# A change to a kernel

A Trainium2 kernel in raw Bass for eight cores. Each change is traced through the code before it is run; then its result is given, and at the end why.

## The inputs

From the reference program:

~~~python
D_MODEL = 1024
BATCH = 8
SEQ = 2048
DEPTH = 1
DEC_BATCH = 16
DEC_SEQ = 32
CHUNK = 64
D_MIX = D_MODEL
D_CONV = D_MIX // 2
CONV_WIDTH = 31
CONV_BUF = CONV_WIDTH - 1
D_HGRN = D_MIX - D_CONV
HGRN_HEADS = 4
HGRN_DK = D_HGRN // HGRN_HEADS
HGRN_DV = D_HGRN // HGRN_HEADS
D_IN = 2 * D_CONV + 4 * D_HGRN
SPLITS = (D_CONV, 2 * D_CONV, 2 * D_CONV + D_HGRN, 2 * D_CONV + 2 * D_HGRN, 2 * D_CONV + 3 * D_HGRN)
N_MEM = 256
MEM_HEADS = 4
MEM_HEAD_DIM = D_MODEL // MEM_HEADS
D_FF = 2816
EPS = 1e-6
def setup_inputs(seed: int = 0) -> dict:
    key = jax.random.key(seed)
    ks = iter(jax.random.split(key, 40))
    def nrm(shape, scale):
        return jax.random.normal(next(ks), shape, jnp.float32) * scale
    def gain(shape):
        return 1.0 + nrm(shape, 0.02)
    return {
        'x_prompt': nrm((BATCH, SEQ, D_MODEL), 1.0),
        'x_sample': nrm((DEC_BATCH, DEC_SEQ, D_MODEL), 1.0),
        'mem_prompt': nrm((BATCH, N_MEM, D_MODEL), 1.0),
        'state_conv': nrm((DEPTH, DEC_BATCH, CONV_BUF, D_CONV), 0.5),
        'state_hgrn': nrm((DEPTH, DEC_BATCH, HGRN_HEADS, HGRN_DK, HGRN_DV), 0.5),
        'cache_mem_k': nrm((DEPTH, DEC_BATCH, N_MEM, MEM_HEADS, MEM_HEAD_DIM), 1.0),
        'cache_mem_v': nrm((DEPTH, DEC_BATCH, N_MEM, MEM_HEADS, MEM_HEAD_DIM), 1.0),
        'ffn1_norm': gain((DEPTH, D_MODEL)),
        'ffn1_w_gate': nrm((DEPTH, D_MODEL, D_FF), D_MODEL ** -0.5),
        'ffn1_w_up': nrm((DEPTH, D_MODEL, D_FF), D_MODEL ** -0.5),
        'ffn1_w_down': nrm((DEPTH, D_FF, D_MODEL), D_FF ** -0.5),
        'mix_norm': gain((DEPTH, D_MODEL)),
        'w_in': nrm((DEPTH, D_MODEL, D_IN), D_MODEL ** -0.5),
        'conv_dw': nrm((DEPTH, CONV_WIDTH, D_CONV), CONV_WIDTH ** -0.5),
        'conv_dw_b': nrm((DEPTH, D_CONV), 0.02),
        'conv_ln_g': gain((DEPTH, D_CONV)),
        'conv_ln_b': nrm((DEPTH, D_CONV), 0.02),
        'hgrn_lb': nrm((DEPTH + 1, D_HGRN), 0.1),
        'hgrn_norm': gain((DEPTH, HGRN_HEADS, HGRN_DV)),
        'w_out': nrm((DEPTH, D_MIX, D_MODEL), D_MIX ** -0.5),
        'mem_norm': gain((DEPTH, D_MODEL)),
        'mem_wk': nrm((DEPTH, D_MODEL, D_MODEL), D_MODEL ** -0.5),
        'mem_wv': nrm((DEPTH, D_MODEL, D_MODEL), D_MODEL ** -0.5),
        'xattn_norm': gain((DEPTH, D_MODEL)),
        'xattn_wq': nrm((DEPTH, D_MODEL, D_MODEL), D_MODEL ** -0.5),
        'xattn_wo': nrm((DEPTH, D_MODEL, D_MODEL), D_MODEL ** -0.5),
        'ffn2_norm': gain((DEPTH, D_MODEL)),
        'ffn2_w_gate': nrm((DEPTH, D_MODEL, D_FF), D_MODEL ** -0.5),
        'ffn2_w_up': nrm((DEPTH, D_MODEL, D_FF), D_MODEL ** -0.5),
        'ffn2_w_down': nrm((DEPTH, D_FF, D_MODEL), D_FF ** -0.5),
        'final_norm': gain((D_MODEL,)),
    }
~~~

## The kernel

This version passes the check below. Parts that the changes do not touch are left out, as marked.

~~~python
import numpy as np
from contextlib import ExitStack
import concourse.bass as bass
import concourse.mybir as mybir
from concourse.bass_utils import run_bass_kernel_spmd
F32 = mybir.dt.float32
BF16 = mybir.dt.bfloat16
AF = mybir.ActivationFunctionType
ALU = mybir.AluOpType
AX = mybir.AxisListType
D = 1024
KC = 8
# ... lines 13 to 16 left out
T = NPR + 2 * NSM
NT = 17
# ... lines 19 to 24 left out
FT = [[0, 1, 2, 3], [4, 5, 6, 7], [8, 9, 10, 11], [12, 13, 14], [15, 16]]
# ... lines 26 to 31 left out
    def wait_ge(self, sem, v):
        if v > self.had.get(sem.name, 0):
            self.had[sem.name] = v
            self.e.wait_ge(sem, v)
def rows_of(t):
    return 128 if t < 16 else 64
def build_nc():
# ... lines 39 to 45 left out
    x_in = din("x_in", [T, D])
# ... lines 47 to 75 left out
    with ExitStack() as st:
# ... lines 77 to 84 left out
        xres = sb("xres", [128, NT, D], F32)
# ... lines 86 to 143 left out
        ustg = [ustg0] + [xres[:, t, :].bitcast(BF16).rearrange("p (c f n) -> p c f n", c=4, f=4) for t in (7, 11)]
# ... lines 145 to 154 left out
        win = [xres[:, 2 * i:2 * i + 2, :].rearrange("p a b -> p (a b)").bitcast(BF16).rearrange("p (k f) -> p k f", k=KC)
               for i in (0, 1, 2, 3)]
        wout = xres[:, 8:12, :].rearrange("p a b -> p (a b)").bitcast(BF16).rearrange("p (c f) -> p c f", c=KC)
        qk0 = xres[:, 12:14, :].rearrange("p a b -> p (a b)").bitcast(BF16)
        qd = [qk0[:, 0:2048].rearrange("p (h n) -> p h n", h=4), at(50176, "qd1", [128, 4, 512], BF16)]
        kd = [qk0[:, 2048:4096].rearrange("p (h n) -> p h n", h=4), at(54272, "kd1", [128, 4, 512], BF16)]
        xr = [xres[:, 14 + i, :] for i in range(3)]
# ... lines 162 to 206 left out
        l_idf = sem("l_idf"); l_xt = [sem(f"l_xt{i}") for i in range(4)]; l_x = [sem(f"l_x{i}") for i in range(5)]; l_gb = sem("l_gb")
        l_wga = sem("l_wga"); l_wua = sem("l_wua")
        l_wg = [sem(f"l_wg{i}") for i in range(2)]
# ... lines 210 to 217 left out
        l_wq = sem("l_wq"); l_wo = sem("l_wo"); l_kv0 = sem("l_kv0"); l_kvs = sem("l_kvs"); l_cvs = sem("l_cvs")
        l_x2 = [sem(f"l_x2{i}") for i in range(4)]
        t_kvo = [sem("t_kvo0"), sem("t_kvo1")]; t_kv = sem("t_kv")
        t_x1 = [sem(f"t_x1{i}") for i in range(5)]; t_xg = [sem("t_xg0"), sem("t_xg1")]
        t_cvo = sem("t_cvo"); t_x2 = sem("t_x2"); t_S = sem("t_S"); t_y = [sem(f"t_y{i}") for i in range(4)]
        s_sq = sem("s_sq"); s_mh = sem("s_mh"); s_ms = sem("s_ms"); s_rs = sem("s_rs")
        s_xn = sem("s_xn"); s_xT = sem("s_xT"); s_xTc = sem("s_xTc"); s_idb = sem("s_idb")
        s_pg = sem("s_pg"); s_pu = sem("s_pu"); s_pd = sem("s_pd"); s_sg = sem("s_sg"); s_h = sem("s_h"); s_xa = sem("s_xa")
        s_kvd = sem("s_kvd"); s_kve = sem("s_kve"); s_toep = sem("s_toep")
        s_cv = sem("s_cv"); s_cg = sem("s_cg"); s_tn = sem("s_tn"); s_cu = sem("s_cu"); s_cue = sem("s_cue")
        s_hz = sem("s_hz"); s_hp = sem("s_hp"); s_hc = sem("s_hc"); s_halo = sem("s_halo")
        s_cvu = sem("s_cvu"); s_acc = sem("s_acc"); s_bs = sem("s_bs"); s_bg = sem("s_bg"); s_lr = sem("s_lr")
        s_yh = sem("s_yh"); s_yT = sem("s_yT"); s_ymc = sem("s_ymc"); s_cop = sem("s_cop"); s_cvo = sem("s_cvo")
        s_lb = sem("s_lb"); s_fc = sem("s_fc"); s_wog = sem("s_wog"); s_SbS = sem("s_SbS")
        s_grp = sem("s_grp"); s_vc = sem("s_vc"); s_gt = sem("s_gt"); s_qs = sem("s_qs")
        s_tf = sem("s_tf"); s_f = sem("s_f"); s_lf = sem("s_lf"); s_gc = sem("s_gc")
        s_eg = sem("s_eg"); s_egn = sem("s_egn"); s_egl = sem("s_egl"); s_qd = sem("s_qd"); s_kd = sem("s_kd")
        s_kT = sem("s_kT"); s_kTc = sem("s_kTc"); s_AT = sem("s_AT"); s_ATm = sem("s_ATm"); s_P = sem("s_P")
        s_U = sem("s_U"); s_S = sem("s_S"); s_Sb = sem("s_Sb"); s_o = sem("s_o"); s_osq = sem("s_osq"); s_rso = sem("s_rso")
        s_yy = sem("s_yy"); s_hT = sem("s_hT"); s_hTc = sem("s_hTc"); s_res = sem("s_res")
        s_qc = sem("s_qc"); s_sc = sem("s_sc"); s_mx = sem("s_mx"); s_nmx = sem("s_nmx")
        s_ex = sem("s_ex"); s_rr = sem("s_rr"); s_Pn = sem("s_Pn"); s_pt = sem("s_pt"); s_PTc = sem("s_PTc")
        s_pv = sem("s_pv"); s_oT = sem("s_oT"); s_ares = sem("s_ares")
        s_y = sem("s_y")
        ITEMS = [(gi, b) for gi in range(len(FG)) for b in range(5)]
        NI = len(ITEMS)
        U = [0]
        DN = [0]
        for gi_, b_ in ITEMS:
            U.append(U[-1] + FG[gi_][1])
            DN.append(DN[-1] + 2 * len(FT[b_]))
        XA = DN[-1]
        UA = U[-1]
        KVS = {7: 0, 8: 1, 9: 2, 10: 3, 12: 4, 13: 5, 14: 6, 15: 7, 16: 8, 17: 9, 19: 10, 20: 11, 22: 12, 23: 13}
        TOEP = {17: [6], 18: [7], 19: [8], 20: [9], 21: [10], 22: [11], 23: [12],
                24: [0, 1], 25: [2, 3], 26: [4, 5], 27: [13, 14], 28: [15]}
        GSEQ = []
        for u_ in range(-7, 17):
            if 0 <= u_ + 3 <= 16:
                GSEQ += [("v", u_ + 3), ("g", u_ + 3)]
            if 0 <= u_ + 7 <= 19:
                GSEQ += [("q", u_ + 7), ("f", u_ + 7)]
            if u_ in (15, 16):
                GSEQ += [("aq", 4 * (u_ - 15) + c_) for c_ in range(4)]
            if 0 <= u_ <= 16:
                GSEQ += [("out", 2 * u_), ("out", 2 * u_ + 1)]
        QPLAN = {0: [(1, 0), (1, 1), (1, 2)], 1: [(1, 3), (1, 4), (1, 5)], 2: [(1, 6), (1, 7)]}
        for a_ in range(3, 15):
            b_ = 2 + (a_ - 3) // 4
            QPLAN[a_] = [(b_, 2 * ((a_ - 3) % 4)), (b_, 2 * ((a_ - 3) % 4) + 1)]
        for a_ in range(-1, 18):
            GSEQ += [("aq", 8 * b_ + c_) for b_, c_ in QPLAN.get(a_, [])]
            if 1 <= a_:
                GSEQ += [("wo", 2 * (a_ - 1)), ("wo", 2 * (a_ - 1) + 1)]
        GPOS = {kg: i for i, kg in enumerate(GSEQ)}
        def made(kind, m):
            return GPOS[(kind, m)] + 1
        ANORM = {-1: [6, 7], 1: [8, 9], 2: [10, 11], 3: [12], 4: [13], 5: [14], 6: [15], 7: [16]}
        def xg_h(i):
            hb = i // 4
            return (xgH[hb % 2], 512) if hb < 4 else (xgS, 64)
        def sp(e):
            w = Waits(e)
            def gain(n, src):
                w.wait_ge(s_xn, n)
                e.dma_start(out=gb[:], in_=src.partition_broadcast(128)).then_inc(l_gb, 16)
            e.dma_start(out=idf[:], in_=ident_d).then_inc(l_idf, 16)
            for t in range(4):
                e.dma_start(out=xres[:, t, :], in_=x_in[t * 128:(t + 1) * 128, :]).then_inc(l_xt[t], 16)
                if t == 0:
# ... lines 288 to 296 stand in the diff
            w.wait_ge(l_wd[1], 16)
            e.dma_start(out=memt[:], in_=mem_in.rearrange("(t p) d -> p t d", p=128)).then_inc(l_mem, 16)
            for tt, dd in ((lb2, lb2_d), (gn, gn_d)):
                e.dma_start(out=tt[:], in_=dd).then_inc(l_sm, 16)
            for tt, dd in ((clg, clg_d), (clb, clb_d)):
                e.dma_start(out=tt[:], in_=dd).then_inc(l_sm, 16)
            gain(NBMEM, n_mem)
            gain(NBMIX, n_mix)
            for s in range(4):
                mt, dh = s // 2, s % 2
                w.wait_ge(s_kve, s + 1)
                e.dma_start(out=mv_out[mt * 128:(mt + 1) * 128, dh * 512:(dh + 1) * 512], in_=kvo[s % 2][:]).then_inc(t_kvo[s % 2], 16)
            e.dma_start(out=v0d, in_=kb[:]).then_inc(t_kv, 16)
            for s in range(4, 8):
                mt, dh = (s - 4) // 2, s % 2
                w.wait_ge(s_kve, s + 1)
                e.dma_start(out=mk_out[mt * 128:(mt + 1) * 128, dh * 512:(dh + 1) * 512], in_=kvo[s % 2][:]).then_inc(t_kvo[s % 2], 16)
            for i in range(3):
                w.wait_ge(s_kve, 10 + 2 * i)
                e.dma_start(out=ktd[i], in_=ktst[:]).then_inc(t_kv, 16)
            for b in range(4):
                n0, n = FB[b]
                w.wait_ge(s_xa, DN[26 + b])
                e.dma_start(out=x1d[n0:n0 + n, :].rearrange("(t p) d -> p t d", p=128),
                            in_=xres[:, FT[b][0]:FT[b][-1] + 1, :]).then_inc(t_x1[b], 16)
            w.wait_ge(s_xa, XA)
            e.dma_start(out=x1d[1920:2048, :], in_=xres[:, 15, :]).then_inc(t_x1[4], 16)
            e.dma_start(out=x1d[2048:2112, :], in_=xres[0:64, 16, :]).then_inc(t_x1[4], 16)
            w.wait_ge(s_pd, XA)
            e.dma_start(out=cbB[:], in_=cb_d.partition_broadcast(128)).then_inc(l_ch, 16)
            w.wait_ge(s_hz, 2)
            for i in range(2):
                e.dma_start(out=hist[i][2:32, :], in_=st_conv[i]).then_inc(l_ch, 16)
            def xg_store(b):
                w.wait_ge(s_xTc, NBMIX + 4 * b + 4)
                e.dma_start(out=xnd[b], in_=xgC[b % 2][:]).then_inc(t_xg[b % 2], 16)
            def xg_load(b):
                w.wait_ge(t_xg[b % 2], 32)
                e.dma_start(out=xgH[b % 2][:], in_=xnd[b]).then_inc(l_xg[b % 2], 16)
            xg_store(0)
            for b in range(4):
                w.wait_ge(s_cu, 4 * b + 4)
                if b >= 2:
                    w.wait_ge(s_cvu, 4 * (b - 1))
                    w.wait_ge(s_halo, b)
                for p in range(4):
                    for cq in range(4):
                        e.dma_start(out=ubuf[b % 2][p * 32:(p + 1) * 32, cq::4, 8:136],
                                    in_=ustg[USTG[b]][cq * 32:(cq + 1) * 32, :, p, :]).then_inc(l_ub[b % 2], 16)
                if b < 3:
                    xg_store(b + 1)
                if b == 2:
                    w.wait_ge(s_toep, 16)
                    e.dma_start(out=tri64[:], in_=tri64_d).then_inc(l_tri, 16)
                    e.dma_start(out=tri32[:], in_=tri32_d).then_inc(l_tri, 16)
                    e.dma_start(out=rstS[:], in_=rst32_d).then_inc(l_rst, 16)
                    w.wait_ge(s_cg, 12)
                    xg_load(0)
                    gain(NBATT, n_xattn)
                    w.wait_ge(t_x1[4], 32)
                    w.wait_ge(t_x1[3], 16)
                    for h in range(3):
                        e.dma_start(out=xr[h], in_=w_out[512 + h * 128:640 + h * 128, :]).then_inc(l_wog[h], 16)
            w.wait_ge(s_cg, 20)
            e.dma_start(out=rstP[:], in_=rst64_d).then_inc(l_rst, 16)
            xg_load(1)
            w.wait_ge(s_cu, 20)
            for p in range(4):
                for cq in range(4):
# ... lines 366 to 369 left out
            def xr_load(t):
                e.dma_start(out=xr[(t + 1) % 3][0:rows_of(t), :],
                            in_=x1d[t * 128:t * 128 + rows_of(t), :]).then_inc(l_xr[(t + 1) % 3], 16)
# ... lines 373 to 382 left out
            def x2_load(b):
                e.dma_start(out=xres[:, 4 * b:4 * b + 4, :],
# ... lines 385 to 415 left out
            e.dma_start(out=xres[:, 12:14, :], in_=x2d[1536:1792, :].rearrange("(t p) d -> p t d", p=128)).then_inc(l_x2[3], 16)
# ... lines 417 to 423 left out
            for t in range(NT):
                w.wait_ge(s_y, t + 1)
                e.dma_start(out=y_out[t * 128:t * 128 + rows_of(t), :], in_=yb[t % 4][0:rows_of(t), :]).then_inc(t_y[t % 4], 16)
# ... lines 427 to 432 left out
        def pool(e):
# ... lines 434 to 440 left out
            def rstds(nb, t0, t1):
                for t in range(t0, t1):
                    rows = rows_of(t)
                    rstd_of_rows(nb + t, t, rows)
# ... lines 445 to 453 left out
            def ffn_first(p, views, part):
                _, wgs, wus, wds = ffn_mem[p][:4]
                wg_v, wu_v, wd_v = views
                if part == 0:
                    e.dma_start(out=wgs[0][:, :, 0:256], in_=wg_v[:, :, 0:256]).then_inc(l_wga, 16)
                    e.dma_start(out=wus[0][:, :, 0:256], in_=wu_v[:, :, 0:256]).then_inc(l_wua, 16)
                elif part == 1:
                    e.dma_start(out=wgs[0][:, :, 256:512], in_=wg_v[:, :, 256:512]).then_inc(l_wg[0], 16)
# ... lines 462 to 464 left out
            def ffn_group(p, views, gi):
# ... lines 466 to 471 left out
                e.dma_start(out=wgs[s][:, :, 0:gf * 128], in_=wg_v[:, :, f0 * 128:(f0 + gf) * 128]).then_inc(l_wg[s], 16)
# ... lines 473 to 482 left out
            w.wait_ge(l_wg[0], 16)
            ffn_first(0, v1, 2)
            rstds(NBF1, 4, 8)
            w.wait_ge(l_x[2], 16)
# ... lines 487 to 531 left out
            w.wait_ge(s_xn, NBMIX + 8)
# ... lines 533 to 538 left out
            w.wait_ge(s_xn, NBMIX + 12)
# ... lines 540 to 560 left out
            def o_root(t):
                rows = rows_of(t)
# ... lines 563 to 584 left out
                if u + 5 <= 19:
                    egl_copy(u + 5)
                if u == 14:
                    rstds(NBATT, 0, 4)
                if u == 16:
                    rstds(NBATT, 4, 8)
            w.wait_ge(s_yy, 17)
            w.wait_ge(s_o, 17)
            for i in range(2):
                e.dma_start(out=Vt[1 + i][:], in_=cv_in[i].rearrange("(t p) d -> p t d", p=128)).then_inc(l_cvs, 16)
            v2 = ffn_views(w2g, w2u, w2d)
            rstds(NBATT, 8, 17)
            w.wait_ge(s_grp, made("aq", 31))
            ffn_first(1, v2, 0)
            ffn_first(1, v2, 1)
            w.wait_ge(t_S, 48)
            w.wait_ge(s_ares, 2)
            ffn_first(1, v2, 2)
            rstds(NBF2, 0, 4)
            w.wait_ge(s_ares, 34)
            ffn_group(1, v2, 1)
            rstds(NBF2, 4, NT)
            for gi in range(2, 6):
                ffn_group(1, v2, gi)
            rstds(NBFIN, 0, NT)
        def pe(e):
            w = Waits(e)
            def norm_T(n, rows=128):
                w.wait_ge(s_idb, 1)
                w.wait_ge(s_xn, n + 1)
                w.wait_ge(s_xTc, n)
                for k in range(KC):
                    mm = e.transpose(out=BF[:, k * 128:k * 128 + rows], in_=xnb[n % 2][0:rows, k * 128:(k + 1) * 128],
                                     identity=idb[0:rows, 0:rows])
                mm.then_inc(s_xT, 1)
            def kv_step(s):
                w.wait_ge(s_xTc, NBMIX)
                w.wait_ge(s_kve, s)
                if s < 8:
                    w.wait_ge(l_wkv, 16 if s < 4 else 32)
                    mt, dh = (s % 4) // 2, s % 2
                    for k in range(KC):
                        mm = e.matmul(B0[:, :], lhsT=mnT[:, k, mt * 128:(mt + 1) * 128], rhs=wkv[:, k, dh * 512:(dh + 1) * 512],
                                      start=(k == 0), stop=(k == KC - 1))
                else:
                    if s >= 10:
                        w.wait_ge(l_ck, 16 * ((s - 10) // 2 + 1))
                    for k in range(KC):
                        mm = e.transpose(out=BF[:, k * 128:(k + 1) * 128], in_=kb[:, s % 2, k * 128:(k + 1) * 128], identity=idb[:])
                mm.then_inc(s_kvd, 1)
            def ffn(p):
                xnT, wgs, wus, wds, sg, hT = ffn_mem[p]
                nb = (NBF1, NBF2)[p]
                def gate_up(i):
                    gi, b = ITEMS[i]
                    gf = FG[gi][1]
                    s = gi % 2
                    n = FB[b][1]
                    nxt = FT[b + 1] if gi == 0 and b < 4 else []
                    k_w = 16 * (3 * p + gi // 2 + 1)
                    w.wait_ge(s_xTc, nb + FT[b][-1] + 1)
                    for fi in range(2 if p == 0 and i == 0 else 0, gf):
                        u = p * UA + U[i] + fi
                        if gi == 0 and fi < 2:
                            w.wait_ge(l_wga, 16 * (p + 1))
                        else:
                            w.wait_ge(l_wg[s], k_w)
                        w.wait_ge(s_sg, u - 1)
                        for k in range(KC):
                            mm = e.matmul(pg[u % 2][:, 0:n], lhsT=wgs[s][:, k, fi * 128:(fi + 1) * 128], rhs=xnT[b][:, k, :],
# ... lines 655 to 661 stand in the diff
                            w.wait_ge(l_wu[s], k_w)
                        w.wait_ge(s_h, u - 1)
                        for k in range(KC):
# ... lines 665 to 671 stand in the diff
                            norm_T(NBMIX + fi)
                def down(i):
                    gi, b = ITEMS[i]
                    gf = FG[gi][1]
                    s = gi % 2
                    d = p * XA + DN[i]
                    w.wait_ge(l_wd[s], 16 * (3 * p + gi // 2 + 1))
                    w.wait_ge(s_h, p * UA + U[i + 1])
                    for ti, t in enumerate(FT[b]):
                        rows = rows_of(t)
                        for dh in range(2):
                            w.wait_ge(s_xa, d - 2)
                            for fi in range(gf):
                                mm = e.matmul(pd[d % 3][0:rows, :], lhsT=hT[i % 2][:, fi, ti * 128:ti * 128 + rows],
                                              rhs=wds[s][:, fi, dh * 512:(dh + 1) * 512], start=(fi == 0), stop=(fi == gf - 1))
                            mm.then_inc(s_pd, 1)
                            d += 1
                def start_up():
                    for h in range(2):
                        c = 256 * h
                        for t in (2 * h, 2 * h + 1):
                            norm_T(NBF1 + t)
                        w.wait_ge(s_xTc, 2 * h + 2)
                        for fi in range(2):
                            w.wait_ge(l_wga, 16)
                            for k in range(KC):
                                mm = e.matmul(pg[fi][:, c:c + 256], lhsT=wgs[0][:, k, fi * 128:(fi + 1) * 128],
                                              rhs=xnT[0][:, k, c:c + 256], start=(k == 0), stop=(k == KC - 1))
                            if h == 1:
                                mm.then_inc(s_pg, 1)
                            w.wait_ge(l_wua, 16)
                            for k in range(KC):
                                mm = e.matmul(pu[fi][:, c:c + 256], lhsT=wus[0][:, k, fi * 128:(fi + 1) * 128],
                                              rhs=xnT[0][:, k, c:c + 256], start=(k == 0), stop=(k == KC - 1))
                            if h == 1:
                                mm.then_inc(s_pu, 1)
                if p == 0:
                    start_up()
                gate_up(0)
                for i in range(NI):
                    if i + 1 < NI:
                        gate_up(i + 1)
                    down(i)
                    if p == 0 and i in (5, 6):
                        norm_T(NBMEM + i - 5)
                    if p == 0 and i in KVS:
                        kv_step(KVS[i])
            def y_T(b, cc):
                w.wait_ge(s_yh, 4 * b + 4)
                w.wait_ge(s_ymc, 4 * b + cc)
                w.wait_ge(s_hc, 2)
                for p in range(4):
                    mm = e.matmul(B7[:, :].rearrange("q (n f) -> q f n", f=4)[:, p, :], lhsT=yh[:, p, cc * 128:(cc + 1) * 128], rhs=idb[:],
                                  start=True, stop=True)
                mm.then_inc(s_yT, 1)
            def y_T_sample():
                w.wait_ge(s_yh, 20)
                w.wait_ge(s_ymc, 16)
                for cc in range(4):
                    for p in range(4):
                        mm = e.matmul(B7[:, cc * 64:(cc + 1) * 64].rearrange("q (s n f) -> q f n s", s=2, f=4)[:, p, :, :],
                                      lhsT=yh[0:16, p, cc * 128:(cc + 1) * 128],
                                      rhs=idb[0:16, 0:16].rearrange("q (n s) -> q n s", s=2), start=True, stop=True)
                mm.then_inc(s_yT, 1)
            def pairs(b, ccs):
                n = MN[b]
                xg = xgC[b % 2] if b < 4 else xgS
                w.wait_ge(s_xTc, NBMIX + min(NT, 4 * b + 4))
                w.wait_ge(l_winc, 32)
                for cc in ccs:
# ... lines 742 to 759 left out
                    if t < NT:
                        norm_T(NBMIX + t, rows_of(t))
# ... lines 762 to 837 left out
            def h_tokens(kind, part, t):
                b = t // 4
                rows = rows_of(t)
# ... lines 841 to 861 left out
            def k_T(t):
                b, lo, rows = t // 4, (t % 4) * 128, rows_of(t)
# ... lines 864 to 869 left out
            def h_scores(t):
                b, lo, rows = t // 4, (t % 4) * 128, rows_of(t)
# ... lines 872 to 887 left out
            def h_o(t):
                b, lo, rows = t // 4, (t % 4) * 128, rows_of(t)
# ... lines 890 to 908 left out
            def h_yT(u, norms):
                rows = rows_of(u)
# ... lines 911 to 917 left out
            def h_out(u, dh):
                rows = rows_of(u)
# ... lines 920 to 941 left out
            def h_slot(u):
# ... lines 943 to 961 left out
                if u == 14:
                    w.wait_ge(s_hTc, 15)
                    norm_T(NBATT)
                    norm_T(NBATT + 1)
# ... lines 966 to 970 left out
                if u == 14:
                    norm_T(NBATT + 2)
                    norm_T(NBATT + 3)
                if u == 16:
                    w.wait_ge(s_hTc, 17)
                    norm_T(NBATT + 4)
                    norm_T(NBATT + 5)
# ... lines 978 to 980 left out
            def scores(a):
                lc, rows, b = (a % 4) * 128, rows_of(a), a // 4
# ... lines 983 to 1003 left out
            def p_T(a, norms):
                rows = rows_of(a)
# ... lines 1006 to 1012 left out
            def p_v(a):
                rows = rows_of(a)
# ... lines 1015 to 1034 left out
            def attn_o(t, dh):
                rows = rows_of(t)
# ... lines 1037 to 1043 left out
            def a_slot(a):
# ... lines 1045 to 1058 left out
                if len(nn) > 0:
                    if 0 <= a <= 16:
                        w.wait_ge(s_PTc, a + 1)
                    norm_T(nn[0], 64 if nn[0] == NBATT + 16 else 128)
# ... lines 1063 to 1068 left out
                if len(nn) > 1:
                    norm_T(nn[1])
# ... lines 1071 to 1077 left out
            pairs(3, range(4))
            y_T(1, 0)
            pairs(4, (0, 1))
            conv_unit(2, 0)
            y_T(1, 1)
            pairs(4, (2, 3))
            y_T(1, 2)
            h_slot(-7)
            y_T(1, 3)
            conv_unit(2, 1)
            conv_unit(2, 2)
            h_slot(-6)
            conv_unit(2, 3)
            h_slot(-5)
            for j in range(4):
                conv_unit(3, j)
                y_T(2, j)
            h_slot(-4)
            conv_unit(4, 0)
            y_T(3, 0)
            conv_unit(4, 1)
            y_T(3, 1)
            conv_unit(4, 2)
            conv_out(0)
            y_T(3, 2)
            conv_unit(4, 3)
            y_T(3, 3)
            h_slot(-3)
            y_T_sample()
            conv_out(1)
            h_slot(-2)
            conv_out(2)
            for u in range(-1, 17):
                h_slot(u)
            for a in range(-1, 18):
                a_slot(a)
            w.wait_ge(s_ares, 34)
            w.wait_ge(s_ex, 68)
            w.wait_ge(s_oT, 34)
            ffn(1)
        def act(e):
            w = Waits(e)
            def square(n, t):
                rows = rows_of(t)
                w.wait_ge(s_sq, n)
                e.activation(out=sqj[0:rows, :], in_=xres[0:rows, t, :], func=AF.Square, scale=1.0 / 32.0,
                             accum_out=ss[0:rows, t:t + 1]).then_inc(s_sq, 1)
            def norm_copy(n, dst, rows=128):
                w.wait_ge(s_xT, n + 1)
                e.copy(out=dst, in_=BF[:, 0:1024].rearrange("p (k t) -> p k t", k=KC)[:, :, 0:rows]).then_inc(s_xTc, 1)
            def xT_slice(xnT, t):
                b = [b for b in range(5) if t in FT[b]][0]
                lo = (t - FT[b][0]) * 128
                return xnT[b][:, :, lo:lo + rows_of(t)]
            def kv_evict(s):
                w.wait_ge(s_kvd, s + 1)
                if s < 8:
                    mt, dh = (s % 4) // 2, s % 2
                    w.wait_ge(t_kvo[s % 2], 16 * (s // 2))
                    if s == 4:
                        w.wait_ge(t_kv, 16)
                    e.copy(out=kvo[s % 2][:], in_=B0[:, :])
                    e.copy(out=kb[:, mt, dh * 512:(dh + 1) * 512], in_=B0[:, :]).then_inc(s_kve, 1)
                else:
                    w.wait_ge(t_kv, 16 + 16 * ((s - 8) // 2))
                    e.copy(out=ktst[:, :, (s % 2) * 128:(s % 2) * 128 + 128],
                           in_=BF[:, 0:1024].rearrange("p (k t) -> p k t", k=KC)).then_inc(s_kve, 1)
            def ffn(p):
                xnT, wgs, wus, wds, sg, hT = ffn_mem[p]
# ... lines 1147 to 1153 stand in the diff
                if p == 0:
                    sq(0)
                    sq(1)
                    cp(0)
                    sq(2)
                    cp(1)
                    sq(3)
                    cp(2)
                    cp(3)
                for i, (gi, b) in enumerate(ITEMS):
                    n = FB[b][1]
                    nxt = FT[b + 1] if gi == 0 and b < 4 else []
                    for fi in range(FG[gi][1]):
                        u = p * UA + U[i] + fi
# ... lines 1168 to 1177 stand in the diff
                            w.wait_ge(s_xa, DN[25] + 2 * fi + 2)
                            square(NBMIX + fi, fi)
                        if p == 0 and i == 28 and fi >= 1:
                            norm_copy(NBMIX + fi - 1, xgC[0][:, :, (fi - 1) * 128:fi * 128])
                        if p == 0 and i == 29 and fi == 0:
                            norm_copy(NBMIX + 3, xgC[0][:, :, 384:512])
                    if p == 0 and i == 4:
                        w.wait_ge(l_mem, 16)
                        for mt in range(2):
                            w.wait_ge(s_sq, NBMEM + mt)
                            e.activation(out=sqj[:], in_=memt[:, mt, :], func=AF.Square, scale=1.0 / 32.0,
                                         accum_out=mss[:, mt:mt + 1]).then_inc(s_sq, 1)
                    if p == 0 and i - 1 in (5, 6):
                        norm_copy(NBMEM + i - 6, mnT[:, :, (i - 6) * 128:(i - 5) * 128])
                    if p == 0 and i - 1 in KVS:
                        kv_evict(KVS[i - 1])
                    if p == 0 and i == 29:
                        w.wait_ge(s_xa, DN[27])
                        for t in range(4, 8):
                            square(NBMIX + t, t)
                    if p == 1 and i > 25:
                        final_squares(i - 1)
                if p == 1:
                    final_squares(NI - 1)
            def final_squares(i):
                for k, t in enumerate(FT[ITEMS[i][1]]):
                    w.wait_ge(s_xa, XA + DN[i] + 2 * k + 2)
                    square(NBFIN + t, t)
            def tanh_gate(b, cc):
                i, n = 4 * b + cc, MN[b]
                w.wait_ge(s_cg, i + 1)
                if i >= 2:
                    w.wait_ge(s_cu, i - 1)
                if i >= 14:
                    w.wait_ge(s_cue, i - 13)
                e.activation(out=tnc[i % 2][:, 0:n], in_=(B3, B4)[i % 2][:, 0:n], func=AF.Tanh, scale=0.5).then_inc(s_tn, 1)
            def mix_copy(t):
                b, lo = t // 4, (t % 4) * 128
                if b < 4:
                    if b >= 2:
                        w.wait_ge(t_xg[b % 2], 16)
                    norm_copy(NBMIX + t, xgC[b % 2][:, :, lo:lo + 128])
                else:
                    norm_copy(NBMIX + t, xgS[:], 64)
            def ymc_out(b, cc):
                w.wait_ge(s_yT, 4 * b + cc + 1)
                w.wait_ge(l_sm, 64)
                e.activation(out=ymc[:, cc, 512 * b:512 * b + 512], in_=B7[:, :], func=AF.Silu,
                             bias=clb[:, cc:cc + 1], scale=clg[:, cc:cc + 1]).then_inc(s_ymc, 1)
            def ymc_sample():
                w.wait_ge(s_yT, 17)
                for cc in range(4):
                    e.activation(out=ymc[:, cc, 2048:2112], in_=B7[:, cc * 64:(cc + 1) * 64], func=AF.Silu,
                                 bias=clb[:, cc:cc + 1], scale=clg[:, cc:cc + 1]).then_inc(s_ymc, 1)
            def conv_slot(b):
                def sq(cc):
                    t = 4 * b + 8 + cc
                    if t < NT:
                        w.wait_ge(s_xa, XA)
                        square(NBMIX + t, t)
                def cp(cc):
                    t = 4 * b + 4 + cc
                    if t < NT:
                        mix_copy(t)
                for cc in range(4):
                    tanh_gate(b, cc)
                    cp(cc)
                    sq(cc)
                if b == 2:
# ... lines 1247 to 1253 left out
            def h_slot(u):
                t = u + 1
                i7, i6, i5 = u + 7, u + 6, u + 5
                if 0 <= t <= 16:
                    rows = rows_of(t)
# ... lines 1259 to 1275 left out
                if 0 <= u + 3 <= 16:
                    v, rows = u + 3, rows_of(u + 3)
# ... lines 1278 to 1315 left out
                if 0 <= t <= 16:
                    rows = rows_of(t)
# ... lines 1318 to 1355 left out
            def exps(a):
                rows = rows_of(a)
# ... lines 1358 to 1365 left out
            def pT_copy(a):
                rows = rows_of(a)
# ... lines 1368 to 1384 left out
                    attn_copy(nn[0])
                if 11 <= a <= 14:
                    norm_copy(NBF2 + a - 11, ffn_mem[1][0][0][:, :, (a - 11) * 128:(a - 10) * 128])
                if len(nn) > 1:
                    attn_copy(nn[1])
                for t in ANORM.get(a + 1, []):
                    if a + 1 >= 0:
                        w.wait_ge(l_x2[t // 4 if t < 14 else 3], 16)
                        w.wait_ge(s_res, 34)
                        square(NBATT + t, t)
                if 10 <= a <= 13:
                    w.wait_ge(s_ares, 2 * (a - 10) + 2)
                    square(NBF2 + a - 10, a - 10)
            ffn(0)
            for b in range(4):
                conv_slot(b)
            w.wait_ge(s_lb, 1)
            e.activation(out=th[:], in_=lbd[:], func=AF.Tanh, scale=0.5).then_inc(s_lb, 1)
            ymc_out(1, 0)
            tanh_gate(4, 0)
            tanh_gate(4, 1)
            ymc_out(1, 1)
            tanh_gate(4, 2)
            tanh_gate(4, 3)
            ymc_out(1, 2)
            h_slot(-7)
            ymc_out(1, 3)
            h_slot(-6)
            h_slot(-5)
            for cc in range(4):
                ymc_out(2, cc)
            h_slot(-4)
            ymc_out(3, 0)
            ymc_out(3, 1)
            cvo_copy(0)
            ymc_out(3, 2)
            ymc_out(3, 3)
            h_slot(-3)
            ymc_sample()
            cvo_copy(1)
            h_slot(-2)
            cvo_copy(2)
            for u in range(-1, 17):
                h_slot(u)
            for a in range(-1, 18):
                a_slot(a)
            ffn(1)
        def dve(e):
            w = Waits(e)
            def norm_scale(n, t, gains):
                rows = rows_of(t)
                w.wait_ge(s_rs, n + 1)
                w.wait_ge(l_gb, 16 * gains)
                w.wait_ge(s_xT, n - 1)
                e.scalar_tensor_tensor(out=xnb[n % 2][0:rows, :], in0=xres[0:rows, t, :], scalar=rstd[0:rows, t:t + 1], in1=gb[0:rows, :],
                                       op0=ALU.mult, op1=ALU.mult).then_inc(s_xn, 1)
            def toep_build(cb):
                w.wait_ge(l_wl, 32)
                w.wait_ge(s_kvd, 8)
                if not 6 <= cb <= 12:
                    w.wait_ge(s_kvd, 14)
                    w.wait_ge(t_kv, 64)
                    w.wait_ge(t_kvo[0], 64)
                    w.wait_ge(t_kvo[1], 64)
                e.tensor_tensor(out=toep[:, cb, :, :], in0=wl[:, cb, :].unsqueeze(2).to_broadcast([128, 34, 32]),
                                in1=sel[:, :].unsqueeze(1).to_broadcast([128, 34, 32]), op=ALU.mult).then_inc(s_toep, 1)
            def ffn(p):
                xnT, wgs, wus, wds, sg, hT = ffn_mem[p]
                nb = (NBF1, NBF2)[p]
# ... lines 1454 to 1460 stand in the diff
                        scale(t)
                def hidden(i):
                    gi, b = ITEMS[i]
                    n = FB[b][1]
                    nxt = FT[b + 1] if gi == 0 and b < 4 else []
                    for fi in range(FG[gi][1]):
                        u = p * UA + U[i] + fi
                        w.wait_ge(s_sg, u + 1)
                        w.wait_ge(s_pu, u + 1)
# ... lines 1470 to 1476 stand in the diff
                            norm_scale(NBMIX + fi - 2, fi - 2, 3)
                        if p == 0 and i == 28 and fi < 2:
                            norm_scale(NBMIX + fi + 2, fi + 2, 3)
                        if p == 1 and i >= 27:
                            final_scale(i - 2, fi)
                    if p == 0 and i in (5, 6):
                        mt = i - 5
                        n = NBMEM + mt
                        w.wait_ge(s_rs, n + 1)
                        w.wait_ge(l_gb, 32)
                        w.wait_ge(s_xT, n - 1)
                        e.scalar_tensor_tensor(out=xnb[n % 2][:], in0=memt[:, mt, :], scalar=mrs[:, mt:mt + 1], in1=gb[:],
                                               op0=ALU.mult, op1=ALU.mult).then_inc(s_xn, 1)
                def final_scale(i, k):
                    tl = FT[ITEMS[i][1]]
                    if k < len(tl):
                        t = tl[k]
                        rows = rows_of(t)
                        w.wait_ge(l_gb, 16 * 6)
                        w.wait_ge(s_rs, NBFIN + t + 1)
                        if t >= 4:
                            w.wait_ge(t_y[t % 4], 16 * (t // 4))
                        e.scalar_tensor_tensor(out=yb[t % 4][0:rows, :], in0=xres[0:rows, t, :], scalar=rstd[0:rows, t:t + 1], in1=gb[0:rows, :],
                                               op0=ALU.mult, op1=ALU.mult).then_inc(s_y, 1)
                def residual(i):
                    gi, b = ITEMS[i]
                    d = p * XA + DN[i]
                    for t in FT[b]:
                        rows = rows_of(t)
                        for dh in range(2):
                            w.wait_ge(s_pd, d + 1)
                            if gi >= 1:
                                w.wait_ge(s_xa, d - 33)
                            e.scalar_tensor_tensor(out=xres[0:rows, t, dh * 512:(dh + 1) * 512], in0=pd[d % 3][0:rows, :], scalar=0.5,
                                                   in1=xres[0:rows, t, dh * 512:(dh + 1) * 512], op0=ALU.mult, op1=ALU.add).then_inc(s_xa, 1)
                            d += 1
                hidden(0)
                for i in range(NI):
                    if i + 1 < NI:
                        hidden(i + 1)
                    residual(i)
                    if p == 0:
                        for cb in TOEP.get(i, []):
                            toep_build(cb)
                if p == 1:
                    for i in (NI - 2, NI - 1):
                        for k in range(4):
                            final_scale(i, k)
            def mix_scale(t):
                if t < NT:
                    w.wait_ge(s_xa, XA)
                    norm_scale(NBMIX + t, t, 3)
            def glu(b, cc):
                i = 4 * b + cc
                bank = (B1, B2)[i % 2]
                tn = tnc[i % 2]
                w.wait_ge(s_cv, i + 1)
                w.wait_ge(s_tn, i + 1)
                if b < 4:
                    if b == 1:
                        w.wait_ge(t_x1[1], 16)
                        w.wait_ge(s_xn, NBMIX + 8)
                    if b == 2:
                        w.wait_ge(l_ub[0], 256)
                    if b == 3:
                        w.wait_ge(t_x1[2], 16)
                        w.wait_ge(s_xn, NBMIX + 12)
                    if b == 3:
                        e.scalar_tensor_tensor(out=uext[:, cc, :], in0=tn[:, 482:512], scalar=1.0, in1=bank[:, 482:512],
# ... lines 1546 to 1619 left out
            def h_res(u, dh):
                rows = rows_of(u)
# ... lines 1622 to 1626 left out
            def h_mask(t):
                rows = rows_of(t)
# ... lines 1629 to 1635 left out
            def h_y(u):
                rows = rows_of(u)
# ... lines 1638 to 1664 left out
            def h_yTc(u):
                rows = rows_of(u)
# ... lines 1667 to 1734 left out
            def maxima(a):
                rows = rows_of(a)
# ... lines 1737 to 1748 left out
            def normalize(a):
                rows = rows_of(a)
# ... lines 1751 to 1759 left out
            def o_copy(a, hb):
                rows = rows_of(a)
# ... lines 1762 to 1766 left out
            def attn_res(t, dh):
                rows = rows_of(t)
                bank = GBANK[GPOS[("wo", 2 * t + dh)] % 3]
                w.wait_ge(s_grp, made("wo", 2 * t + dh))
                e.tensor_tensor(out=xres[0:rows, t, dh * 512:(dh + 1) * 512], in0=bank[0:rows, :],
                                in1=xres[0:rows, t, dh * 512:(dh + 1) * 512], op=ALU.add).then_inc(s_ares, 1)
# ... lines 1773 to 1868 left out
def make_in_maps(inp):
# ... lines 1870 to 1885 left out
    for b in range(N_CORES):
        m = dict(shared)
        m["x_in"] = np.ascontiguousarray(np.concatenate(
# ... lines 1889 to 1912 left out
~~~

## The check

Each version is built for the chip and then run in the instruction-level simulator with its race detector on. The run must end, and the outputs must be finite and agree with the reference within bounds. A version can fail by a data race, a semaphore race, a deadlock, NaN or inf, wrong values, a read of memory that it has not written, or a refusal by the build. The simulator fills memory that was never written with NaN and refuses most reads of bytes that still belong to an earlier tile.

## Change 1, to the kernel above

~~~diff
--- before.py
+++ after.py
@@ -288,9 +288,14 @@
                     gain(0, n_ffn1)
             for g in range(1, 4):
                 if g == 1:
-                    w.wait_ge(l_wua, 16)
-                else:
-                    w.wait_ge(l_x[g - 1], 16)
+                    w.wait_ge(l_wg[0], 16)
+                    for t in range(4):
+                        w.wait_ge(s_xn, t + 1)
+                        e.dma_start(out=xres[:, 4 + t, :], in_=x_in[512 + t * 128:640 + t * 128, :]).then_inc(l_xt[t], 16)
+                    continue
+                w.wait_ge(l_xt[3], 32)
+                if g == 3:
+                    w.wait_ge(l_x[2], 16)
                 e.dma_start(out=xres[:, 4 * g:4 * g + 4, :],
                             in_=x_in[g * 512:(g + 1) * 512, :].rearrange("(t p) d -> p t d", p=128)).then_inc(l_x[g], 16)
             e.dma_start(out=xres[0:64, 16, :], in_=x_in[2048:2112, :]).then_inc(l_x[4], 16)
@@ -655,7 +660,8 @@
                                           start=(k == 0), stop=(k == KC - 1))
                         mm.then_inc(s_pg, 1)
                         if fi == 3 and len(nxt) >= 3:
-                            norm_T(nb + nxt[2], rows_of(nxt[2]))
+                            j = 1 if p == 0 and i == 0 else 2
+                            norm_T(nb + nxt[j], rows_of(nxt[j]))
                         if gi == 0 and fi < 2:
                             w.wait_ge(l_wua, 16 * (p + 1))
                         else:
@@ -665,7 +671,7 @@
                             mm = e.matmul(pu[u % 2][:, 0:n], lhsT=wus[s][:, k, fi * 128:(fi + 1) * 128], rhs=xnT[b][:, k, :],
                                           start=(k == 0), stop=(k == KC - 1))
                         mm.then_inc(s_pu, 1)
-                        for j in ((), (0,), (1,), (3,))[fi] if p == 1 or i > 0 else ((), (), (0, 1), (3,))[fi]:
+                        for j in ((), (0,), (1,), (3,))[fi] if p == 1 or i > 0 else ((), (), (0,), (2, 3))[fi]:
                             if j < len(nxt):
                                 norm_T(nb + nxt[j], rows_of(nxt[j]))
                         if p == 0 and i == 28:
@@ -1147,7 +1153,7 @@
                 nb = (NBF1, NBF2)[p]
                 def sq(t):
                     if p == 0:
-                        w.wait_ge(l_xt[t] if t < 4 else l_x[t // 4], 16)
+                        w.wait_ge(l_xt[t % 4] if t < 8 else l_x[t // 4], 32 if 4 <= t < 8 else 16)
                     square(nb + t, t)
                 def cp(t):
                     norm_copy(nb + t, xT_slice(xnT, t), rows_of(t))
@@ -1168,10 +1174,10 @@
                         w.wait_ge(s_pg, u + 1)
                         w.wait_ge(s_h, u - 1)
                         e.activation(out=sg[u % 2][:, 0:n], in_=pg[u % 2][:, 0:n], func=AF.Silu).then_inc(s_sg, 1)
-                        for j in ((0, 1), (2, 3), (), ())[fi]:
+                        for j in ((0, 1), (2, 3), (), ())[fi] if p == 1 or i > 0 else ((), (0, 1), (2, 3), ())[fi]:
                             if j < len(nxt):
                                 sq(nxt[j])
-                        for j in ((), (0,), (1,), (2, 3))[fi]:
+                        for j in ((), (0,), (1,), (2, 3))[fi] if p == 1 or i > 0 else ((), (), (0,), (1, 2, 3))[fi]:
                             if j < len(nxt):
                                 cp(nxt[j])
                         if p == 0 and i == 27:
@@ -1454,7 +1460,7 @@
                 gains = (1, 5)[p]
                 def scale(t):
                     if p == 0:
-                        w.wait_ge(l_xt[t] if t < 4 else l_x[t // 4], 16)
+                        w.wait_ge(l_xt[t % 4] if t < 8 else l_x[t // 4], 32 if 4 <= t < 8 else 16)
                     norm_scale(nb + t, t, gains)
                 if p == 0:
                     for t in range(4):
@@ -1470,7 +1476,7 @@
                         if i >= 2:
                             w.wait_ge(s_pd, p * XA + DN[i - 1])
                         e.tensor_tensor(out=hT[i % 2][:, fi, 0:n], in0=sg[u % 2][:, 0:n], in1=pu[u % 2][:, 0:n], op=ALU.mult).then_inc(s_h, 1)
-                        for j in ((0, 1), (2,), (3,), ())[fi]:
+                        for j in ((0, 1), (2,), (3,), ())[fi] if p == 1 or i > 0 else ((), (0, 1), (2,), (3,))[fi]:
                             if j < len(nxt):
                                 scale(nxt[j])
                         if p == 0 and i == 27 and fi >= 2:
~~~

### Trace

1. Hunks in diff order.
 - SP: the load of `xres[:, 4:8, :]` on `l_x[1]` becomes four loads, one per tile, on `l_xt[0..3]`. Each waits on `s_xn`, after one wait on `l_wg[0]`. The g=2 and g=3 loads now both wait on `l_xt[3]` at 32, and g=3 also on `l_x[2]`. The SP wait on `l_wua` goes.
 - PE, `fi == 3` after pg: item 0 of p=0 transposes `nxt[1]` instead of `nxt[2]`.
 - PE, after pu: item 0 of p=0 takes `((), (), (0,), (2, 3))`. The old tuple was `((), (), (0, 1), (3,))`.
 - ACT `sq`: tiles 4 to 7 wait on `l_xt[t % 4]` at 32.
 - ACT item 0: squares at fi 1 and 2, copies at fi 2 and 3.
 - DVE `scale`: the same new wait for tiles 4 to 7.
 - DVE item 0: scales (0,1), 2, 3 move to fi 1, 2, 3.

2. Addresses of the new loads. For t=0 the load reads `x_in[512:640]` into xres tile 4; for t=3 it reads `x_in[896:1024]` into tile 7. Together they cover the 512 rows of the old g=1 load. The operands are [128, 1024] F32 on both sides, DRAM to SBUF on the SP queue, which is legal. The `continue` skips the old group load, so tiles 4 to 7 are written once.

3. Does a second DMA on `l_xt[t]` make a semaphore race? The first increment takes it to 16 and the second to 32. The Trainium skill's DMA page warns that two DMAs in flight on one semaphore can fill each other's count. Here the second is issued only after `w.wait_ge(s_xn, t + 1)`. That increment comes from `norm_scale` of tile t, after DVE has waited for `l_xt[t]` at 16, so the first has landed. The ACT wait at 16 precedes `square(t)`, which raises `s_sq`; `s_rs` follows from the Pool rstd step, and `norm_scale` waits on `s_rs` at n+1. The waits at 16 are therefore ordered before the second increment begins, provided the unprinted body of `rstd_of_rows` takes its input after `s_sq`, as its role requires. Closed by `w.wait_ge(s_xn, t + 1)`.

4. Can the new waits be dropped by the `Waits` cache? `wait_ge` emits when v exceeds the remembered value. ACT and DVE remember 16 for each `l_xt`, so 32 is emitted. SP has nothing remembered for `l_wg[0]`, and `s_xn` goes 1, 2, 3, 4. All of these are emitted.

5. Is the SP wait `l_wg[0]` at 16 safe against later increments? Part 1 of `ffn_first` makes the first. The next on `l_wg[0]` is group 2, slot 0, which replaces weights that item 1 (tiles 4 to 7) still uses. Group 2 can only be loaded safely after those items, which need SP's loads issued after this wait. The slot-free wait itself is in left-out lines, but the changed code does not alter it. Pool itself waits `l_wg[0]` at 16 before part 2, so part 1 is issued before Pool needs tile 4.

6. Is `l_x[1]` still awaited anywhere? It now receives nothing, so any wait on it would hang. The printed waits on it were SP's `l_x[g - 1]` with g=2, and `l_x[t // 4]` in `sq` and `scale`. SP now uses `l_xt[3]` at 32, and the other two use it only from t=8. Pool's printed wait is `l_x[2]`, after `rstds(NBF1, 4, 8)`. Left-out Pool lines are not visible; none printed names `l_x[1]`.

7. Can SP's start hang? `s_xn` at 1 to 4 needs tiles 0 to 3, the gain row already issued, and PE's `start_up` transposes `norm_T(0)` and `norm_T(1)` with ACT's `cp(0)` and `cp(1)`. None needs tile 4. `s_xT` for `norm_scale(3)` must reach 2, met by `norm_T(0)` and `norm_T(1)`. Then the four loads go out, `l_xt[3]` reaches 32, and g=2 and g=3 follow. Pool's `l_x[2]` wait comes after rstds of tiles 4 to 7, which need only the loads already issued. No cycle.

8. Item 0 by hand. gf is 4, since part 0 and part 1 load columns 0:256 and 256:512. After start-up `s_pg`=`s_pu`=2, `s_xT`=`s_xTc`=`s_xn`=4.
 - ACT fi=0: Silu, `s_sg`=1. fi=1: Silu needs `s_h` at 0, `s_sg`=2; then squares of 4 and 5, `s_sq`=6. Pool gives `s_rs`=6.
 - DVE fi=0: `s_h`=1. fi=1: `s_h`=2; `scale(4)` needs `s_rs` 5 and `s_xT` 3; `scale(5)` needs `s_rs` 6 and `s_xT` 4. `s_xn`=6.
 - PE fi=2: pg needs `s_sg` 1, pu needs `s_h` 1; `norm_T(4)` needs `s_xn` 5 and `s_xTc` 4. `s_xT`=5.
 - ACT fi=2: Silu of u=2 needs `s_pg` 3 and `s_h` 1; squares 6 and 7; `cp(4)` needs `s_xT` 5, giving `s_xTc`=5.
 - DVE fi=2: product needs `s_sg` 3 and `s_pu` 3; `scale(6)` needs `s_rs` 7 and `s_xT` 5, giving `s_xn`=7.

9. Same item, fi=3.
 - PE: pg u=3 needs `s_sg` 2; `norm_T(5)` needs `s_xn` 6 and `s_xTc` 5, `s_xT`=6. pu u=3 needs `s_h` 2, `s_pu`=4, raised before the next transposes.
 - ACT: Silu needs `s_pg` 4, raised before `norm_T(5)`, and `s_h` 2. `cp(5)` gives `s_xTc`=6.
 - PE `norm_T(6)` needs `s_xn` 7 and `s_xTc` 6, so `s_xT`=7. `cp(6)` gives `s_xTc`=7.
 - DVE: product needs `s_sg` 4 and `s_pu` 4; `scale(7)` needs `s_rs` 8 and `s_xT` 6, giving `s_xn`=8.
 - PE `norm_T(7)` needs `s_xn` 8 and `s_xTc` 7; `cp(7)` gives 8.
 Then `gate_up(1)` waits `s_xTc` at 8. No engine waits on a step behind its own. Order 4, 5, 6, 7 is the same on PE, ACT and DVE.

10. Buffer reuse. `xnb[n % 2]` is rewritten by `norm_scale(n)` after `s_xT` at n-1, so the transpose n-2 has finished. `BF` is rewritten by `norm_T(n)` after `s_xTc` at n. Neither guard depends on the slot, so shifting slots leaves them intact. `sqj` is guarded by `s_sq` at n.

11. Other items. With i > 0 or p == 1 every conditional picks the old tuple; the PE `j` is 2 there, so item 1 gives orders 0, 1, 2, 3. Item 3 has a three-tile `nxt`: j=2 at fi=3, and j=3 is filtered by `j < len(nxt)`. Middle item 1 squares tiles 8 to 11 after `l_x[2]` at 16, loaded by SP.

12. Later readers and writers of xres tiles 4 to 7. `residual` on DVE follows DVE's own waits for `l_xt[0..3]` at 32 made in `scale`. SP's `x1d` stores follow `s_xa`. The lost `l_wua` wait on SP only held back a load into xres; PE keeps its own `l_wua` waits.

13. Weighing. No fault was met. The riskiest new access is the second use of `l_xt[t]`, closed by `w.wait_ge(s_xn, t + 1)`; the riskiest order is item 0, which runs through by hand. What remains is an unseen wait on `l_x[1]`. The forecast is that the version passes.

Verdict before the run: it passes the check (chance of passing: 90 in 100).

### Result

The version passed the check.

## Why change 1 passed

A near version failed with a semaphore race:

~~~text
SemaphoreRace: SP (I-16927) increments semaphore 104:l_xt3 from 16 to 32 and is not ordered after DVE (I-12971)'s wait for it >= 16, which can be met by SP (I-16922) (incremented it to 16) and also by this update: on hardware the wait may pass after either.
~~~

From that version to this one:

~~~diff
--- before.py
+++ after.py
@@ -291,4 +291,5 @@
                     w.wait_ge(l_wg[0], 16)
                     for t in range(4):
+                        w.wait_ge(s_xn, t + 1)
                         e.dma_start(out=xres[:, 4 + t, :], in_=x_in[512 + t * 128:640 + t * 128, :]).then_inc(l_xt[t], 16)
                     continue
~~~

The change reuses `l_xt[0..3]`: each semaphore now rises to 16 for tile t and to 32 for tile 4+t. That breaks if the second DMA's increment is ordered neither after an earlier wait for 16 nor after the first load's increment, because that wait could then be satisfied by either load.

The line that prevents this is `w.wait_ge(s_xn, t + 1)` before each new load. The increment of `s_xn` to t+1 comes from `norm_scale` of tile t, and DVE reaches it only after its wait for `l_xt[t]` at 16 in `scale`. The same instruction waits on `s_rs`, which follows ACT's square of the tile and so ACT's own wait for 16. Both waits therefore precede the second increment.

The near version differs only by lacking this line. There SP went on after `l_wg[0]` at 16, which does not order the second load on `l_xt[3]` after DVE's wait for 16. The message shows the result: SP I-16927 raises `l_xt3` from 16 to 32, not ordered after DVE I-12971's wait, which SP I-16922 or this update can meet. The deciding rule is the message's: an increment that can meet a wait which did not count it must be ordered after that wait or after the increments that the wait counted. The Trainium skill's DMA page gives the ground, since two DMAs in flight on one semaphore can fill each other's count.

On a chip. No chip run of this version is shown, and a pass in the simulator leaves that open.

The trace in hindsight. The forecast was right. Step 3 decided it: it named the second use of `l_xt[t]` as the risk and closed it with `w.wait_ge(s_xn, t + 1)`, the line whose absence the near version's message punishes. One step is false without bearing on the verdict: step 11 gives the three-tile `nxt` to item 3. With `nxt = FT[b + 1]` and `FT[3] = [12, 13, 14]` it belongs to item 2, while item 3's `nxt` is `[15, 16]`, two tiles, so `len(nxt) >= 3` skips the transpose after pg there. Recounting item 0 gives `s_xT`, `s_xTc` and `s_xn` at 8 at its end, as steps 8 and 9 have it. Step 3 rested on the left-out body of `rstd_of_rows`, step 5 on the left-out slot wait before group 2, and step 6 on left-out Pool lines. The pass settles, for the simulator, that no unmet wait on `l_x[1]` remains and that item 0's new order does not deadlock.

To carry over. When a change gives a DMA semaphore a second load, check that the second load is issued after every engine's wait for the first count or after the first load has landed, for instance through a semaphore raised after such a wait.
